# A change to a kernel

A Trainium2 kernel in raw Bass. Each change is traced through the code before it is run; then its result is given, and at the end why.

## The inputs

From the reference program:

~~~python
D_MODEL = 1024
BATCH = 1
SEQ = 128
DEPTH = 2
DEC_BATCH = 1
DEC_SEQ = 128
PAST_LEN = 128
GRID_W = 64
HD = 64
A_HEADS = 8
A_KV_HEADS = 2
A_GROUP = A_HEADS // A_KV_HEADS
WINDOW = 128
BLK = 128
B_HEADS = 4
B_HD = 64
C_HEADS = 8
C_NOPE = 64
C_ROPE = 32
C_V = 64
Q_LORA = 256
KV_LORA = 128
BRANCH_A = A_HEADS * HD
BRANCH_B = B_HEADS * 2 * B_HD
BRANCH_C = C_HEADS * C_V
IN_SPLITS = (A_HEADS * HD, A_KV_HEADS * HD, A_KV_HEADS * HD,
             B_HEADS * 2 * B_HD, B_HEADS * 2 * B_HD, B_HEADS * 2 * B_HD,
             Q_LORA, KV_LORA, C_ROPE, 3 * D_MODEL)
IN_COLS = sum(IN_SPLITS)
N_EXPERTS = 64
TOP_K = 6
N_GROUPS = 8
TOPK_GROUPS = 4
F_EXPERT = 256
F_SHARED = 256
ROUTED_SCALE = 2.5
QBLK = 128
ROPE_BASE = 10000.0
EPS = 1e-6
NEG = -1e30
kernel_name = "hybrid_diffusion_prefix_trunk_step"
~~~

The reference program's inputs, by name, type and shape:

~~~text
x_prompt: float32 [1, 128, 1024]
x_sample: float32 [1, 128, 1024]
cache_swa_k: float32 [1, 2, 128, 2, 64]
cache_swa_v: float32 [1, 2, 128, 2, 64]
cache_dif_k: float32 [1, 2, 128, 4, 2, 64]
cache_dif_v: float32 [1, 2, 128, 4, 128]
cache_mla_ckv: float32 [1, 2, 128, 128]
cache_mla_kpe: float32 [1, 2, 128, 32]
c: float32 [1, 1024]
c_ctx: float32 [1024]
w_mod: float32 [2, 1024, 6144]
b_mod: float32 [2, 6144]
norm_attn_pre: float32 [2, 1024]
norm_attn_post: float32 [2, 1024]
norm_ffn_pre: float32 [2, 1024]
norm_ffn_post: float32 [2, 1024]
w_in: float32 [2, 1024, 5792]
swa_sink: float32 [2, 8]
dif_lq1: float32 [2, 64]
dif_lk1: float32 [2, 64]
dif_lq2: float32 [2, 64]
dif_lk2: float32 [2, 64]
dif_subln: float32 [2, 128]
mla_q_norm: float32 [2, 256]
mla_w_uq: float32 [2, 256, 768]
mla_kv_norm: float32 [2, 128]
mla_w_ukv: float32 [2, 128, 1024]
w_branch_a: float32 [2, 512, 1024]
w_branch_b: float32 [2, 512, 1024]
w_branch_c: float32 [2, 512, 1024]
w_out: float32 [2, 1024, 1024]
router_w: float32 [2, 1024, 64]
router_bias: float32 [2, 64]
moe_w_gate: float32 [2, 64, 1024, 256]
moe_w_up: float32 [2, 64, 1024, 256]
moe_w_down: float32 [2, 64, 256, 1024]
shared_w_gate: float32 [2, 1024, 256]
shared_w_up: float32 [2, 1024, 256]
shared_w_down: float32 [2, 256, 1024]
~~~

## The kernel

This version passes the check below. Parts that the changes do not touch are left out, as marked.

~~~python
import math
from contextlib import ExitStack
import numpy as np
import concourse.bass as bass
from concourse import mybir
from concourse.bass import ds
F32 = mybir.dt.float32
I32 = mybir.dt.int32
U32 = mybir.dt.uint32
ALU = mybir.AluOpType
ACT = mybir.ActivationFunctionType
X = mybir.AxisListType.X
P = 128
D = 1024
KC = D // P
T = 256
DEPTH = 2
GRID_W = 64
ROPE_BASE = 10000.0
EPS = 1e-6
A_HEADS, A_KV, HD = 8, 2, 64
B_HEADS = 4
C_HEADS, C_NOPE, C_ROPE, C_V = 8, 64, 32, 64
C_QK = C_NOPE + C_ROPE
Q_LORA, KV_LORA = 256, 128
N_EXPERTS, N_GROUPS, TOP_K, TOPK_GROUPS, F_EXPERT = 64, 8, 6, 4, 256
ROUTED_SCALE = 2.5
CAP = 64
ROUNDS_OF_8 = CAP // 8
HALF = D // 2
ROW = HALF + N_EXPERTS
TABLE_ROWS = 2 * T
XG = 4
QA, KA, VA = 0, 512, 640
QD, KD, VD = 768, 1280, 1792
QC, KVC, KPE, GL = 2304, 2560, 2688, 2720
RING_SLOTS = 12
LOADS = 60
EXPERT_LOADS = 3 * N_EXPERTS
ROUNDS = LOADS // RING_SLOTS
PASS_ROUNDS = EXPERT_LOADS // RING_SLOTS
MOD_BATCH = 4
L_MOD = (0, 4, 10, 16, 22, 28)
L_QA, L_KVA, L_QD, L_KD, L_VD, L_QC = (8, 9), 14, (15, 20), (21, 26), (27, 32), 33
L_GL01, L_UQ, L_GL, L_BR, L_OUT, L_SH = 34, 36, 37, 47, 53, 57
Z_JOBS, Z_QC, Z_KVC, Z_GL = 23, 9, 10, 11
PREP_JOBS = 25
NORMS = 7
SQ_PARTS = (4, 1, 1, 1, 4, 4, 4)
UNITS = 18
XR = 2 * KC
VECTOR_STEPS = 249
PASS_STEPS = 16
TAIL_STEPS = 12
ATT = [(br, t, g) for br in "ABC" for t, n in ((0, 2), (1, 4)) for g in range(n)]
def projections_out(job):
    return job + 1 + (job >= 2) + (job >= Z_KVC)
def rope_tables(dim, rows, first):
# ... lines 59 to 62 left out
    cos, sin, swap = np.ones((P, P), np.float32), np.zeros((P, P), np.float32), np.zeros((P, P), np.float32)
# ... lines 64 to 67 left out
        cos[r], sin[r] = np.cos(angle), np.sin(angle)
# ... lines 69 to 73 left out
CONSTS = ("ident", "ones", "cos_ab", "sin_ab", "swap_ab", "cos_c", "sin_c", "swap_c")
def constants():
    tables = [np.eye(P, dtype=np.float32), np.ones((P, P), np.float32)]
    tables += rope_tables(HD, P, 0)
    tables += rope_tables(C_ROPE, C_QK, C_NOPE)
    tables.append(np.tile(T - np.arange(T, dtype=np.float32), (P, 1)))
    tables.append((TABLE_ROWS + np.arange(P) // CAP).astype(np.float32)[:, None])
    lam = [[0.8 - 0.6 * math.exp(-0.3 * l), 1.0 - (0.8 - 0.6 * math.exp(-0.3 * l))] for l in range(DEPTH)]
    return np.concatenate(tables, axis=1), np.array(lam, np.float32)
def hybrid_layers(nc, a, o):
    with ExitStack() as ctx:
        def sb(name, shape, dt=F32):
            return ctx.enter_context(nc.sbuf_tensor(name, shape, dt))
        def sem(name):
            return ctx.enter_context(nc.semaphore(name))
        PS = ctx.enter_context(nc.psum_tensor("PS", [P, 8, 512], F32))
# ... lines 90 to 92 left out
        cst = {n: const[:, i * P:(i + 1) * P] for i, n in enumerate(CONSTS)}
# ... lines 94 to 118 left out
        table = nc.dram_tensor("h2_table", (TABLE_ROWS, ROW), F32, kind="Internal").ap()
        region = sb("region", [P, 23584])
        def view(at, *dims):
            n = math.prod(dims)
            v = region[:, at:at + n]
            if len(dims) == 2:
                return v.rearrange("p (a b) -> p a b", a=dims[0])
            if len(dims) == 3:
                return v.rearrange("p (a b c) -> p a b c", a=dims[0], b=dims[1])
            return v
# ... lines 129 to 139 left out
        qA = view(8192, 4, T)
        qB = view(9216, 4, T)
        qC = view(10240, C_HEADS, T)
        kA = view(12288, 384)
        kB = view(12672, B_HEADS, 384)
        kC = view(14208, C_HEADS, 384)
        vA = view(17280, 3, P)
        vB = view(17664, 3, 512)
        vC = view(19200, 3, 512)
        mod_rows = view(19200, 3, 512)
        sq_lora = view(19200, 3, T)
        prob = view(20736, 2, 512)
        probT = view(21760, 2, 512)
        rope_t = view(20736, 512)
        lam_in = view(21248, 4, HD)
        lam_t = view(21504, 2, HD)
        qcn = view(21760, 2, T)
# ... lines 157 to 187 left out
        r_most, r_np = view(2794, 1), view(2795, 1)
        def norm_scratch(at, n):
            return [region[:, at + i * n:at + (i + 1) * n] for i in range(3)]
        ring_in = [sem(f"ring_in{i}") for i in range(RING_SLOTS)]
# ... lines 192 to 198 left out
        mod_done, mod_staged, mod_tr, mod_read, mod_ready = (
            sem("mod_done"), sem("mod_staged"), sem("mod_tr"), sem("mod_read"), sem("mod_ready"))
        sq_ready, ssq_ready, ssq_read, lora_ready = (
            sem("sq_ready"), sem("ssq_ready"), sem("ssq_read"), sem("lora_ready"))
        hn_ready, h_ready = sem("hn_ready"), sem("h_ready")
        z_done, z_ev = sem("z_done"), sem("z_ev")
        gate_ready = sem("gate_ready")
        prep_done, prep_ev = sem("prep_done"), sem("prep_ev")
# ... lines 207 to 224 left out
        vector_step = sem("vector_step")
# ... lines 226 to 231 left out
        def at_layer(ap, l):
            return ap[ds(l, 1)]
        def slot_cols(n, width):
            return ring[:, n % RING_SLOTS, 0:KC * width].rearrange("p (k n) -> p k n", k=KC)
        def wide(n):
            return ring[:, n % RING_SLOTS, :].rearrange("p (k n) -> p k n", k=4)
        def down_slot(n):
            return ring[:, n % RING_SLOTS, :].rearrange("p (f n) -> p f n", f=2)
        def apart(engine):
            engine.sem_inc(taken, 1)
# ... lines 242 to 247 left out
                def load(n, dst, src, base=rounds):
                    sp.wait_ge(ring_free, (base + n // RING_SLOTS) * RING_SLOTS + n % RING_SLOTS + 1)
                    sp.dma_start(dst, src).then_inc(ring_in[n % RING_SLOTS], 16)
                def load_block(n):
                    load(n, ring[:, n % RING_SLOTS, :], blocks[ds(l, 1), n].rearrange("o p w -> p (o w)"))
                for n in range(LOADS):
                    load_block(n)
                def load_expert(n, e, part, base):
                    load(n, ring[:, n % RING_SLOTS, :], expert_blocks[ds(l, 1), ds(e, 1), part].rearrange("o e p w -> p (o e w)"), base)
                def experts_pass(base):
                    def load_gate_up(n, e, base=base):
                        load_expert(n, e, 0, base)
                        load_expert(n + 1, e, 1, base)
                    def load_down(n, e, base=base):
                        load_expert(n, e, 2, base)
# ... lines 263 to 283 left out
        def _(pool):
# ... lines 285 to 294 left out
            with pool.Fori(0, DEPTH) as l:
# ... lines 296 to 312 left out
                pool.dma_start(st_kpe[:, 0:C_NOPE], at_layer(a["cache_mla_ckv"][0], l)[:, :, 0:C_NOPE].rearrange("o s d -> s (o d)")).then_inc(caches_in, 16)
                pool.dma_start(st_kpe[:, C_NOPE:C_QK], at_layer(a["cache_mla_kpe"][0], l).rearrange("o s d -> s (o d)")).then_inc(caches_in, 16)
                pool.dma_start(vA[:, 2, :], at_layer(a["cache_swa_v"][0], l).rearrange("o s h d -> s (o h d)")).then_inc(caches_in, 16)
                pool.dma_start(vB[:, 2, :], at_layer(a["cache_dif_v"][0], l).rearrange("o s h d -> s (o h d)")).then_inc(caches_in, 16)
                pool.dma_start(w_kvk.rearrange("p k n -> p (k n)"), at_layer(a["w_kvk"], l).rearrange("o p n -> p (o n)")).then_inc(weights_in, 16)
                pool.dma_start(w_ukv.rearrange("p h n -> p (h n)"), at_layer(a["mla_w_ukv"], l).rearrange("o p n -> p (o n)")).then_inc(weights_in, 16)
                pool.wait_ge(z_ev, l * projections_out(Z_JOBS - 1) + projections_out(8))
                apart(pool)
                pool.dma_start(at_layer(o["swa_v"][0], l).rearrange("o s h d -> s (o h d)"), vA[:, 0, :]).then_inc(state_out, 16)
                pool.dma_start(at_layer(o["dif_v"][0], l).rearrange("o s h d -> s (o h d)"), vB[:, 0, :]).then_inc(state_out, 16)
                pool.wait_ge(prep_ev, l * PREP_JOBS + 14)
                apart(pool)
                pool.dma_start(at_layer(o["dif_k"][0], l).rearrange("o s h m d -> s (o h m d)"), state[:, 0:512]).then_inc(state_out, 16)
# ... lines 326 to 364 left out
        def _(pe):
            stage = view(0, 2, D)
            crow = view(2048, D)
            def transpose(out, in_, n=P):
                return pe.transpose(out, in_, ident[0:n, 0:n])
# ... lines 370 to 382 left out
            with pe.Fori(0, DEPTH) as l:
                before_l = pe.snap(passes, min_val=0, max_val=8)
                rounds = pe.snap(l * ROUNDS + before_l * PASS_ROUNDS)
                def arrived(n, base=None):
                    count = (rounds if base is None else base) + (n // RING_SLOTS + 1)
                    pe.wait_ge(ring_in[n % RING_SLOTS], count * 16)
                def sum_squares(n, src, chunks, out, frees=0):
                    before_n = sum(SQ_PARTS[:n])
                    for c in range(chunks):
                        if SQ_PARTS[n] == 4 and c % 2 == 0:
                            pe.wait_ge(sq_ready, l * sum(SQ_PARTS) + (before_n + c // 2 + 1))
                        elif SQ_PARTS[n] == 1 and c == 0:
                            pe.wait_ge(sq_ready, l * sum(SQ_PARTS) + (before_n + 1))
                        last = pe.matmul(out, ones, src[:, c, :], start=(c == 0), stop=(c == chunks - 1))
                        if c == 0 and frees:
                            release(last, frees)
                    return last
                def release(first, loads=1):
                    first.then_inc(ring_free, loads)
                MOD_BANK = (1, 5, 6)
                def mod_batch(batch, frees=0):
                    group, half = divmod(batch, 2)
                    for g in range(MOD_BATCH):
                        arrived(L_MOD[batch] + g)
                    for k in range(KC):
                        for g in range(MOD_BATCH):
                            w = slot_cols(L_MOD[batch] + g, 256)
                            last = pe.matmul(PS[32 * g:32 * g + 32, MOD_BANK[group], half * 256:half * 256 + 256], condT[:, k, :], w[:, k, :],
                                             start=(k == 0), stop=(k == KC - 1), skip_group_check=True)
                            if k == 0 and g == 0 and frees:
                                release(last, frees)
                            if k == KC - 1 and (half == 0 or g < 3):
                                release(last)
                    if half:
                        last.then_inc(mod_done, 1)
                def mod_transposes(group):
                    pe.wait_ge(mod_staged, l * 3 + group + 1)
                    for q_ in range(4):
                        last = transpose(PS[:, MOD_BANK[group], q_ * P:(q_ + 1) * P], mod_rows[:, group, q_ * P:(q_ + 1) * P])
                    last.then_inc(mod_tr, 1)
# ... lines 423 to 429 left out
                def cached_keys():
                    pe.wait_ge(caches_in, (l + 1) * 7 * 16)
                    for h in range(4):
                        last = transpose(PS[:, 2, h * P:(h + 1) * P], st_kb[:, h * P:(h + 1) * P])
                    last.then_inc(prep_done, 1)
                    transpose(PS[:, 3, 0:P], st_ka)
                    transpose(PS[:, 3, P:2 * P], st_ckv)
                    transpose(PS[0:C_QK, 3, 2 * P:3 * P], st_kpe).then_inc(prep_done, 1)
                def bank_emptied(j):
                    if j >= 2:
                        pe.wait_ge(z_ev, l * projections_out(Z_JOBS - 1) + projections_out(j - 2))
                def project(j, n, releases=1):
                    arrived(n)
                    bank_emptied(j)
                    w = slot_cols(n, 256)
                    for m in range(2):
                        for k in range(KC):
                            last = pe.matmul(PS[:, j % 2, m * T:(m + 1) * T], w[:, k, m * P:(m + 1) * P], hT[:, k, :],
                                             start=(k == 0), stop=(k == KC - 1))
                            if m == 0 and k == 0 and releases:
                                release(last)
                    last.then_inc(z_done, 1)
# ... lines 452 to 472 left out
                        last = pe.matmul(PS[:, 0, T + t * P:T + (t + 1) * P], hT[:, k, t * P:(t + 1) * P], w[:, k, P:2 * P],
                                         start=(k == 0), stop=(k == KC - 1))
                last.then_inc(z_done, 1)
                project(3, L_QD[0])
                mod_batch(3, frees=1)
                cached_keys()
                project(4, L_QD[1])
                project(5, L_KD[0])
                pe.wait_ge(mod_read, l * 3 + 1)
                mod_batch(4, frees=1)
                mod_transposes(1)
                project(6, L_KD[1], 0)
                def project_rows(j, n):
                    arrived(n)
                    bank_emptied(j)
                    w = slot_cols(n, 256)
                    for t in range(2):
                        for k in range(KC):
                            last = pe.matmul(PS[:, j % 2, t * T:(t + 1) * T], hT[:, k, t * P:(t + 1) * P], w[:, k, :],
                                             start=(k == 0), stop=(k == KC - 1))
                            if t == 0 and k == 0:
                                release(last)
                    last.then_inc(z_done, 1)
                project_rows(7, L_VD[0])
                mod_batch(5, frees=1)
                project_rows(8, L_VD[1])
                mod_transposes(2)
                project(Z_QC, L_QC)
                pe.wait_ge(weights_in, (l + 1) * 2 * 16)
                bank_emptied(Z_KVC)
                for k in range(KC):
                    last = pe.matmul(PS[:, 0, 0:T], w_kvk[:, k, 0:P], hT[:, k, :], start=(k == 0), stop=(k == KC - 1))
                    if k == 0:
                        release(last)
                for k in range(KC):
                    last = pe.matmul(PS[0:C_QK, 0, T:2 * T], w_kvk[:, k, C_NOPE:C_NOPE + C_QK], hT[:, k, :],
                                     start=(k == 0), stop=(k == KC - 1))
                last.then_inc(z_done, 1)
                def gate_job(g):
                    project(Z_GL + g, L_GL01 + g if g < 2 else L_GL + g - 2, g > 0)
                def projected(j):
                    pe.wait_ge(z_ev, l * projections_out(Z_JOBS - 1) + projections_out(j))
                def prep_bank(i):
                    if i >= 5:
                        pe.wait_ge(prep_ev, l * PREP_JOBS + i - 4)
                    return 2 + i % 5
                gate_job(0)
                pe.wait_ge(mod_read, l * 3 + 3)
                projected(6)
                for i, src in ((2, qA[:, :, P:T]), (3, qB[:, :, P:T]), (4, kB[:, :, P:T])):
                    b = prep_bank(i)
                    pe.matmul(PS[:, b, :], cst["swap_ab"], src, start=True, stop=True).then_inc(prep_done, 1)
                projected(Z_KVC)
                b = prep_bank(5)
                pe.matmul(PS[:, b, 0:P], cst["swap_ab"], kA[:, P:T], start=True, stop=True)
                pe.matmul(PS[0:C_QK, b, P:T], cst["swap_c"][0:C_QK, 0:C_QK], kC[0:C_QK, 0, P:T], start=True, stop=True).then_inc(prep_done, 1)
                b = prep_bank(6)
                for h in range(4):
                    last = transpose(PS[:, b, h * P:(h + 1) * P], kB[:, h, 0:P])
                last.then_inc(prep_done, 1)
                sum_squares(1, sq_lora, 2, PS[:, 7, 0:T]).then_inc(ssq_ready, 1)
                gate_job(1)
                pe.wait_ge(ssq_read, l * NORMS + 2)
                pe.wait_ge(sq_ready, l * sum(SQ_PARTS) + sum(SQ_PARTS[:3]))
                pe.matmul(PS[:, 7, 0:T], ones, sq_lora[:, 2, :], start=True, stop=True).then_inc(ssq_ready, 1)
                arrived(L_UQ)
                pe.wait_ge(lora_ready, l * 2 + 1)
                w = ring[:, L_UQ % RING_SLOTS, 0:2 * C_HEADS * C_QK].rearrange("p (k n) -> p k n", k=2)
                for i in range(4):
                    b = prep_bank(7 + i)
                    for h in range(2):
                        for k in range(2):
                            last = pe.matmul(PS[0:C_QK, b, h * T:(h + 1) * T], w[:, k, (2 * i + h) * C_QK:(2 * i + h + 1) * C_QK],
                                             qcn[:, k, :], start=(k == 0), stop=(k == 1))
                            if i == 0 and h == 0 and k == 0:
                                release(last)
                    last.then_inc(prep_done, 1)
                project(Z_GL + 2, L_GL)
                for i in range(2):
                    b = prep_bank(11 + i)
                    pe.wait_ge(prep_ev, l * PREP_JOBS + 9 + 2 * i)
                    pe.matmul(PS[0:C_QK, b, :], cst["swap_c"][0:C_QK, 0:C_QK], qC[0:C_QK, 4 * i:4 * i + 4, P:T],
                              start=True, stop=True).then_inc(prep_done, 1)
                pe.wait_ge(lora_ready, l * 2 + 2)
                b = prep_bank(13)
                transpose(PS[:, b, 0:P], kA[:, 0:P])
                transpose(PS[:, b, P:2 * P], ckvT[:, 0:P])
                transpose(PS[:, b, 2 * P:2 * P + C_QK], kC[0:C_QK, 0, 0:P], C_QK).then_inc(prep_done, 1)
                gate_job(3)
                for h in range(C_HEADS):
                    b = prep_bank(14 + h)
                    pe.matmul(PS[0:C_NOPE, b, 0:384], w_ukv[:, h, 0:C_NOPE], ckvT, start=True, stop=True).then_inc(prep_done, 1)
                for t in range(3):
                    b = prep_bank(22 + t)
                    pe.matmul(PS[:, b, :], ckvT[:, t * P:(t + 1) * P], w_ukv[:, :, C_NOPE:C_NOPE + C_V],
                              start=True, stop=True).then_inc(prep_done, 1)
                def scores(u):
                    br, t, g = ATT[u]
                    b = 2 + 2 * (u % 2)
                    q0, k0, kn = t * P, t * P, P + t * P
                    if u < 2:
                        pe.wait_ge(prep_ev, l * PREP_JOBS + PREP_JOBS)
                    else:
                        pe.wait_ge(prob_exp, (l * UNITS + u - 1) * 4)
# ... lines 577 to 593 left out
                def transposes(u):
                    br = ATT[u][0]
                    pe.wait_ge(prob_ready, l * UNITS + u + 1)
                    if u >= 1:
                        pe.wait_ge(probT_ready, l * UNITS + u)
                    for i in range(2 if br == "B" else 4):
                        last = transpose(PS[:, 6, i * P:(i + 1) * P], prob[:, u % 2, i * P:(i + 1) * P])
                    last.then_inc(prob_tr, 1)
# ... lines 602 to 720 left out
                    def gate_up(e, part):
                        n = part if e == 0 else 2 + 3 * (e - 1) + part
                        arrived(n, base)
                        w = ring[:, n % RING_SLOTS, :].rearrange("p (k f c) -> p k f c", k=4, f=2)
                        for k in range(4):
                            for f in range(2):
                                last = pe.matmul(PS[f * CAP:(f + 1) * CAP, e % 2, 0:2 * P], xe[:, e % 2, 2 * k + part, :], w[:, k, f, :],
                                                 start=(part == 0 and k == 0), stop=(part == 1 and k == 3), skip_group_check=True)
                                if k == 0 and f == 0 and (part == 1 or e == 1):
                                    release(last)
                        if part == 1:
                            last.then_inc(gu_done, 1)
                    def transpose_hidden(e):
                        pe.wait_ge(hid_ready, done + (e + 1))
                        transpose(PS[:, e % 2, 2 * P:3 * P], hid_rows[:, e % 2, :]).then_inc(hid_tr, 1)
# ... lines 736 to 749 left out
                    def transpose_inputs(e, frees=0):
                        pe.wait_ge(xg_in[e % XG], q * (16 * N_EXPERTS // XG) + 16 * (e // XG + 1))
                        if e >= 1:
                            pe.wait_ge(xe_ready, done + e)
                        for c in range(4):
                            last = transpose(PS[:, 3, c * P:(c + 1) * P], xg[:, e % XG, c * P:(c + 1) * P])
                            if c == 0 and frees:
                                release(last)
                        last.then_inc(xe_tr, 1)
                    def combine(e, frees=0):
                        pe.wait_ge(og_ready, done + (e + 1))
                        pe.wait_ge(hot_ready, done + (e + 1))
                        for c in range(4):
                            for half in range(2):
                                ch = 4 * half + c
                                rows = slice(half * CAP, (half + 1) * CAP)
                                last = pe.matmul(PS[:, 4 + ch // 2, (ch % 2) * T:(ch % 2 + 1) * T], og[rows, e % 2, c * P:(c + 1) * P],
                                                 hot[rows, e % 2, :], start=False, stop=True, skip_group_check=True)
                                if c == 0 and half == 0 and frees:
                                    release(last)
                        last.then_inc(comb_done, 1)
# ... lines 771 to 803 left out
        def _(act):
            def bank(b):
                return PS[:, b, :]
            def halves(b):
                return b.rearrange("p (m t) -> p m t", m=2)
            act.wait_ge(start_tr, 5)
# ... lines 810 to 812 left out
            with act.Fori(0, DEPTH) as l:
                before_l = act.snap(passes, min_val=0, max_val=8)
                def squares(dst, src):
                    act.activation(dst, src, ACT.Square).then_inc(sq_ready, 1)
                def squares_in_parts(dst, src, part_ready):
                    for part in range(4):
                        part_ready(part)
                        squares(dst[:, 2 * part:2 * part + 2, :], src[:, 2 * part:2 * part + 2, :])
                def modulate(call, dst, scale, shift):
                    act.wait_ge(mod_ready, l * 2 + call + 1)
                    for c in range(KC):
                        act.wait_ge(hn_ready, l * 2 * KC + call * KC + c + 1)
                        for t in range(2):
                            act.activation(dst[:, c, t * P:(t + 1) * P], dst[:, c, t * P:(t + 1) * P], ACT.Identity,
                                           scale=scale[:, c, t:t + 1], bias=shift[:, c, t:t + 1]).then_inc(h_ready, 1)
                def projected(j):
                    act.wait_ge(z_done, l * Z_JOBS + j + 1)
                    return bank(j % 2)
                squares_in_parts(sq_x, xT, lambda part: act.wait_ge(x_ready, l * XR + 4 * (part + 1)))
                act.wait_ge(x_ready, (l + 1) * XR)
                def stage_mod(group):
                    act.wait_ge(mod_done, l * 3 + group + 1)
                    act.activation(mod_rows[:, group, :], bank((1, 5, 6)[group]), ACT.Copy).then_inc(mod_staged, 1)
                stage_mod(0)
                modulate(0, hT, pre1, modT[:, 0:KC, :])
                for j in range(2):
                    act.activation(qA[:, 2 * j:2 * j + 2, :], halves(projected(j)), ACT.Copy).then_inc(z_ev, 1)
                b = projected(2)
                act.activation(kA[:, 0:T], b[:, 0:T], ACT.Copy).then_inc(z_ev, 1)
                act.activation(vA[:, 0:2, :], halves(b[:, T:2 * T]), ACT.Copy).then_inc(z_ev, 1)
                for j in (3, 4):
                    if j == 4:
                        stage_mod(1)
                    act.activation(qB[:, 2 * j - 6:2 * j - 4, :], halves(projected(j)), ACT.Copy).then_inc(z_ev, 1)
                for j in (5, 6):
                    act.activation(kB[:, 2 * j - 10:2 * j - 8, 0:T], halves(projected(j)), ACT.Copy).then_inc(z_ev, 1)
                for j in (7, 8):
                    if j == 8:
                        stage_mod(2)
                    act.activation(vB[:, 0:2, (j - 7) * T:(j - 6) * T], halves(projected(j)), ACT.Copy).then_inc(z_ev, 1)
                act.activation(qcT, halves(projected(Z_QC)), ACT.Copy).then_inc(z_ev, 1)
                b = projected(Z_KVC)
                act.activation(kvcT, b[:, 0:T], ACT.Copy).then_inc(z_ev, 1)
                act.activation(kC[0:C_QK, 0, 0:T], b[0:C_QK, T:2 * T], ACT.Copy).then_inc(z_ev, 1)
                act.wait_ge(z_ev, l * projections_out(Z_JOBS - 1) + projections_out(Z_KVC))
                act.wait_ge(mod_tr, l * 3 + 3)
                squares(sq_lora[:, 0:2, :], qcT)
                squares(sq_lora[:, 2, :], kvcT)
                act.wait_ge(lam_dot, l + 1)
                act.activation(lame[:, 0:2], lame[:, 2:4], ACT.Exp).then_inc(lam_exp, 1)
                def gate_exp(g):
                    act.activation(gates[:, 2 * g:2 * g + 2, :], halves(projected(Z_GL + g)), ACT.Exp, scale=-1.0).then_inc(z_ev, 1)
                for g in range(4):
                    gate_exp(g)
                def exponentiate(u):
# ... lines 868 to 881 left out
                def copy_probT(u):
                    n = 2 if ATT[u][0] == "B" else 4
                    act.wait_ge(prob_tr, l * UNITS + u + 1)
                    if u >= 2:
                        act.wait_ge(pv_done, l * UNITS + u - 1)
                    act.activation(probT[:, u % 2, 0:n * P], PS[:, 6, 0:n * P], ACT.Copy).then_inc(probT_ready, 1)
                act.wait_ge(prep_ev, l * PREP_JOBS + PREP_JOBS)
                for s in range(UNITS + 1):
                    if s < UNITS:
# ... lines 891 to 898 left out
                for j in range(4):
                    act.wait_ge(wout_done, l * 4 + j + 1)
                    act.activation(aT[:, 2 * j:2 * j + 2, :], halves(bank(4 + j)), ACT.Copy).then_inc(a_ready, 1)
                    act.wait_ge(a_ready, l * 4 + j + 1)
                    squares(sq_a[:, 2 * j:2 * j + 2, :], aT[:, 2 * j:2 * j + 2, :])
# ... lines 904 to 907 left out
                for j in range(4):
                    t, half = divmod(j, 2)
                    act.wait_ge(htok_tr, l * 4 + j + 1)
                    act.activation(h2x[:, t, half, 0:HALF], bank(4 + j), ACT.Copy).then_inc(htok_ready, 1)
                act.wait_ge(shared_gu, l * 2 + 1)
                act.activation(ssig, halves(bank(1)), ACT.Tanh, scale=0.5).then_inc(shared_tanh, 1)
# ... lines 914 to 919 left out
                    def take_inputs(e):
                        act.wait_ge(xe_tr, done + (e + 1))
                        act.activation(xe[:, e % 2].rearrange("p k s -> p (k s)"), bank(3), ACT.Copy).then_inc(xe_ready, 1)
                    def half_tanh(e):
                        act.wait_ge(gu_done, done + (e + 1))
                        if e >= 2:
                            act.wait_ge(hid_ready, done + (e - 1))
                        act.activation(th[:, e % 2, :], PS[:, e % 2, 0:P], ACT.Tanh, scale=0.5).then_inc(tanh_ready, 1)
                    def take_out(e):
                        act.wait_ge(down_done, done + (e + 1))
                        if e >= 2:
                            act.wait_ge(comb_done, done + (e - 1))
                        act.activation(og[:, e % 2, :], bank(2), ACT.Copy).then_inc(og_ready, 1)
# ... lines 933 to 950 left out
        def _(dve):
            ve = nc.vector
            class Chain:
                def __init__(self, semaphore, base):
                    self.semaphore, self.base, self.n = semaphore, base, 0
                def __call__(self, ins, own=False):
                    self.add(ins)
                    dve.wait_ge(self.semaphore, self.base + self.n)
                    if own:
                        apart(dve)
                def add(self, ins):
                    self.n += 1
                    ins.then_inc(self.semaphore, 1)
# ... lines 964 to 976 left out
            with dve.Fori(0, DEPTH) as l:
                before_l = dve.snap(passes, min_val=0, max_val=8)
                step = Chain(vector_step, l * VECTOR_STEPS)
                def per_column(v, shape, axis):
                    return v.unsqueeze(axis).broadcast_to(shape)
                def rstd(n, src, channels, scratch):
                    var, y, t = scratch
                    dve.wait_ge(ssq_ready, l * NORMS + n + 1)
                    ve.tensor_scalar(var, src, 1.0 / channels, EPS, ALU.mult, ALU.add).then_inc(ssq_read, 1)
                    dve.wait_ge(ssq_read, l * NORMS + n + 1)
                    step(ve.tensor_scalar(t.bitcast(I32), var.bitcast(I32), 1, None, ALU.arith_shift_right))
                    step(ve.tensor_scalar(y.bitcast(I32), t.bitcast(I32), -1.0, float(0x5F3759DF), ALU.mult, ALU.add))
                    for _ in range(3):
                        step(ve.scalar_tensor_tensor(out=t, in0=y, scalar=-0.5, in1=y, op0=ALU.mult, op1=ALU.mult))
                        step(ve.tensor_tensor(t, t, var, ALU.mult))
                        step(ve.scalar_tensor_tensor(out=y, in0=t, scalar=1.5, in1=y, op0=ALU.add, op1=ALU.mult))
                    return y
                def normalise_x(n, dst, src, scratch):
                    r = rstd(n, src, D, scratch)
                    for c in range(KC):
                        ve.tensor_tensor(dst[:, c, :], xT[:, c, :], r, ALU.mult).then_inc(hn_ready, 1)
                def add_normalised(n, a_, src, post, scratch, done):
                    r = rstd(n, src, D, scratch)
                    step(ve.tensor_tensor(a_, a_, per_column(r, [P, KC, T], 1), ALU.mult))
                    add_scaled(a_, post, done)
                def add_scaled(a_, post, done):
                    for c in range(KC):
                        for t in range(2):
                            xs_ = xT[:, c, t * P:(t + 1) * P]
                            ve.scalar_tensor_tensor(out=xs_, in0=a_[:, c, t * P:(t + 1) * P], scalar=post[:, c, t:t + 1], in1=xs_,
                                                    op0=ALU.mult, op1=ALU.add).then_inc(done, 1)
# ... lines 1008 to 1014 left out
                def gain(c0, n=KC):
                    return per_column(parT[:, c0:c0 + n], [P, n, 2], 2)
                def mod_add(group):
                    dve.wait_ge(mod_tr, l * 3 + group + 1)
                    src = PS[:, (1, 5, 6)[group], :].rearrange("p (a b g r) -> p a g b r", a=2, b=2, g=4)
                    for a_ in range(2):
                        m = 16 * group + 8 * a_
                        dst = modT[:, m:m + 8, :].rearrange("p (g b) t -> p g b t", b=2)
                        bias = parT[:, m:m + 8].rearrange("p (g b) -> p g b", b=2).unsqueeze(3).broadcast_to([P, 4, 2, 2])
                        ins = ve.tensor_tensor(dst, src[:, a_, :, :, 0:2], bias, ALU.add)
                        if a_ == 0:
                            step(ins)
                        else:
                            ins.then_inc(mod_read, 1)
                    dve.wait_ge(mod_read, l * 3 + group + 1)
                mod_add(0)
                ve.scalar_tensor_tensor(out=pre1[:], in0=modT[:, 8:16, :], scalar=1.0, in1=gain(48), op0=ALU.add, op1=ALU.mult).then_inc(mod_ready, 1)
                def prep(i):
                    dve.wait_ge(prep_done, l * PREP_JOBS + i + 1)
                    return PS[:, 2 + i % 5, :]
                b = prep(0)
                ve.tensor_copy(kB[:, :, T:T + P], b.rearrange("p (h s) -> p h s", h=4)).then_inc(prep_ev, 1)
                b = prep(1)
                step(ve.tensor_copy(kA[:, T:T + P], b[:, 0:P]))
                step(ve.tensor_copy(ckvT[:, T:T + P], b[:, P:2 * P]))
                ve.tensor_copy(kC[C_NOPE:C_QK, :, T:T + P], per_column(b[C_NOPE:C_QK, 2 * P:3 * P], [C_ROPE, C_HEADS, P], 1)).then_inc(prep_ev, 1)
                dve.wait_ge(lam_loaded, (l + 1) * 4 * 16)
                step(ve.tensor_tensor(lam_t, lam_in[:, 0:2, :], lam_in[:, 2:4, :], ALU.mult))
                ve.reduce_sum(lame[:, 2:4], lam_t, X).then_inc(lam_dot, 1)
                mod_add(1)
                mod_add(2)
                step(ve.scalar_tensor_tensor(out=pre2[:], in0=modT[:, 32:40, :], scalar=1.0, in1=gain(64), op0=ALU.add, op1=ALU.mult))
                step(ve.tensor_tensor(post2[:], modT[:, 40:48, :], gain(72), ALU.mult))
                ve.tensor_tensor(post1[:], modT[:, 16:24, :], gain(56), ALU.mult).then_inc(mod_ready, 1)
                dve.wait_ge(lam_exp, l + 1)
                step(ve.tensor_tensor(lame[:, 2:3], lame[:, 1:2], lame[:, 0:1], ALU.subtract))
                step(ve.tensor_tensor(lame[:, 3:4], lame[:, 2:3], lamc[:, 0:1], ALU.subtract))
                def rotate(dst, swapped, cos, sin, tmp):
                    step(ve.tensor_tensor(tmp, swapped, sin, ALU.mult))
                    step(ve.tensor_tensor(dst, dst, cos, ALU.mult))
                    return ve.tensor_tensor(dst, dst, tmp, ALU.add)
                rope4 = rope_t.rearrange("p (h s) -> p h s", h=4)
                for i, dst in ((2, qA), (3, qB), (4, kB)):
                    b = prep(i).rearrange("p (h s) -> p h s", h=4)
                    rotate(dst[:, :, P:T], b, per_column(cst["cos_ab"], [P, 4, P], 1), per_column(cst["sin_ab"], [P, 4, P], 1), rope4).then_inc(prep_ev, 1)
                    dve.wait_ge(prep_ev, l * PREP_JOBS + i + 1)
                b = prep(5)
                step(rotate(kA[:, P:T], b[:, 0:P], cst["cos_ab"], cst["sin_ab"], rope_t[:, 0:P]))
                rk = slice(C_NOPE, C_QK)
                step(rotate(kC[rk, 0, P:T], b[rk, P:T], cst["cos_c"][rk, :], cst["sin_c"][rk, :], rope_t[rk, P:T]))
                ve.tensor_copy(kC[rk, 1:C_HEADS, 0:T], kC[rk, 0:1, 0:T].broadcast_to([C_ROPE, C_HEADS - 1, T])).then_inc(prep_ev, 1)
                b = prep(6)
                ve.tensor_copy(state[:, 0:512], b).then_inc(prep_ev, 1)
                r = rstd(1, PS[:, 7, 0:T], Q_LORA, norm_scratch(19968, T))
                step(ve.scalar_tensor_tensor(out=qcn[:, 0, :], in0=qcT[:, 0, :], scalar=parT[:, 80:81], in1=r, op0=ALU.mult, op1=ALU.mult))
                ve.scalar_tensor_tensor(out=qcn[:, 1, :], in0=qcT[:, 1, :], scalar=parT[:, 81:82], in1=r, op0=ALU.mult, op1=ALU.mult).then_inc(lora_ready, 1)
                dve.wait_ge(lora_ready, l * 2 + 1)
                r = rstd(2, PS[:, 7, 0:T], KV_LORA, norm_scratch(19968, T))
                ve.scalar_tensor_tensor(out=ckvT[:, 0:T], in0=kvcT, scalar=parT[:, 82:83], in1=r, op0=ALU.mult, op1=ALU.mult).then_inc(lora_ready, 1)
                for i in range(4):
                    b = prep(7 + i)
                    ve.tensor_copy(qC[0:C_QK, 2 * i:2 * i + 2, :], b[0:C_QK, :].rearrange("p (h t) -> p h t", h=2)).then_inc(prep_ev, 1)
                dve.wait_ge(prep_ev, l * PREP_JOBS + 11)
                qk = slice(0, C_QK)
                for i in range(2):
                    b = prep(11 + i)[qk].rearrange("p (h s) -> p h s", h=4)
                    rotate(qC[qk, 4 * i:4 * i + 4, P:T], b, per_column(cst["cos_c"][qk, :], [C_QK, 4, P], 1),
                           per_column(cst["sin_c"][qk, :], [C_QK, 4, P], 1), rope4[qk]).then_inc(prep_ev, 1)
                    dve.wait_ge(prep_ev, l * PREP_JOBS + 12 + i)
                b = prep(13)
                step(ve.tensor_copy(state[:, 512:768], b[:, 0:2 * P]))
                ve.tensor_copy(state[:, 768:800], b[:, 2 * P + C_NOPE:2 * P + C_QK]).then_inc(prep_ev, 1)
                for h in range(C_HEADS):
                    b = prep(14 + h)
                    ve.tensor_copy(kC[0:C_NOPE, h, :], b[0:C_NOPE, 0:384]).then_inc(prep_ev, 1)
                for t in range(3):
                    b = prep(22 + t)
                    ve.tensor_copy(vC[:, t, :], b).then_inc(prep_ev, 1)
                def finish_gate(g):
                    dve.wait_ge(z_ev, l * projections_out(Z_JOBS - 1) + projections_out(Z_GL + g))
                    v = gates[:, 2 * g:2 * g + 2, :]
                    step(ve.tensor_scalar(v, v, 1.0, None, ALU.add))
                    ve.reciprocal(v, v).then_inc(gate_ready, 1)
# ... lines 1098 to 1132 left out
                def heads_out(u):
                    br, t, g = ATT[u]
                    dve.wait_ge(pv_done, l * UNITS + u + 1)
                    q_ = {"A": qA, "B": qB, "C": qC}[br]
                    if t == 0:
                        ins = ve.tensor_copy(q_[:, 2 * g:2 * g + 2, 0:P], PS[:, 7, 0:T].rearrange("p (h s) -> p h s", h=2))
                    else:
                        ins = ve.tensor_copy(q_[:, g, P:T], PS[:, 7, 0:P])
                    ins.then_inc(o_ready, 1)
# ... lines 1142 to 1170 left out
                FAR = 3.0e38
# ... lines 1172 to 1249 left out
                    def hidden(e):
                        dve.wait_ge(tanh_ready, done + (e + 1))
                        ve.scalar_tensor_tensor(out=act_g, in0=th[:, e % 2, :], scalar=1.0, in1=PS[:, e % 2, 0:P],
                                                op0=ALU.add, op1=ALU.mult).then_inc(expert_step, 1)
                        dve.wait_ge(expert_step, done + (e + 1))
                        ve.scalar_tensor_tensor(out=hid_rows[:, e % 2, :], in0=PS[:, e % 2, P:2 * P], scalar=xg[:, e % XG, HALF + e:HALF + e + 1],
                                                in1=act_g, op0=ALU.mult, op1=ALU.mult).then_inc(hid_ready, 1)
                    def spread(e):
                        if e >= 2:
                            dve.wait_ge(comb_done, done + (e - 1))
                        ve.tensor_scalar(hot[:, e % 2, :], tokkey, keyT[:, e:e + 1], None, ALU.is_equal).then_inc(hot_ready, 1)
                    def copy_hidden(e):
                        dve.wait_ge(hid_tr, done + (e + 1))
                        ve.tensor_copy(hid[:, e % 2, :], PS[:, e % 2, 2 * P:3 * P]).then_inc(hidT_ready, 1)
# ... lines 1264 to 1273 left out
def rows_by_partition(w):
    rows, n = w.shape[-2:]
    lead = w.shape[:-2]
    v = w.reshape(*lead, rows // P, P, n)
    return np.ascontiguousarray(np.moveaxis(v, -3, -2)).reshape(*lead, P, rows // P * n)
# ... lines 1279 to 1281 left out
        def put(n, matrix):
            packed = rows_by_partition(matrix)
            out[l, n, :, :packed.shape[-1]] = packed
# ... lines 1285 to 1308 left out
def pack_experts(w):
    def halves_of(name):
        return w[name].reshape(DEPTH, N_EXPERTS, 2, 4, P, 2, P)
    gate_up = np.stack([halves_of("moe_w_gate"), halves_of("moe_w_up")], axis=6)
    gate_up = gate_up.transpose(0, 1, 2, 4, 3, 5, 6, 7).reshape(DEPTH, N_EXPERTS, 2, P, 2048)
    down = rows_by_partition(w["moe_w_down"]).reshape(DEPTH, N_EXPERTS, 1, P, 2048)
    return np.ascontiguousarray(np.concatenate([gate_up, down], axis=2))
_INS = ["x_prompt", "x_sample", "cache_swa_k", "cache_swa_v", "cache_dif_k", "cache_dif_v", "cache_mla_ckv",
# ... lines 1317 to 1319 left out
_OUTS = {"y_prompt": (1, P, D), "y_sample": (1, P, D), "swa_k": (1, DEPTH, P, A_KV, HD), "swa_v": (1, DEPTH, P, A_KV, HD),
         "dif_k": (1, DEPTH, P, B_HEADS, 2, HD), "dif_v": (1, DEPTH, P, B_HEADS, 2 * HD), "ckv": (1, DEPTH, P, KV_LORA),
         "kpe": (1, DEPTH, P, C_ROPE)}
def kernel(**inputs):
# ... lines 1324 to 1333 left out
    ins = {name: nc.dram_tensor(f"in_{name}", v.shape, mybir.dt.from_np(v.dtype), kind="ExternalInput").ap()
           for name, v in arrays.items()}
    outs = {name: nc.dram_tensor(f"out_{name}", shape, F32, kind="ExternalOutput").ap() for name, shape in _OUTS.items()}
# ... lines 1337 to 1340 left out
~~~

## The check

Each version is built for the chip and then run in the instruction-level simulator with its race detector on. The run must end, and the outputs must be finite and agree with the reference within bounds. A version can fail by a data race, a semaphore race, a deadlock, NaN or inf, wrong values, a read of memory that it has not written, or a refusal by the build. The simulator fills memory that was never written with NaN and refuses most reads of bytes that still belong to an earlier tile.

## Change 1, to the kernel above

~~~diff
--- before.py
+++ after.py
@@ -41,9 +41,9 @@
 PASS_ROUNDS = EXPERT_LOADS // RING_SLOTS
 MOD_BATCH = 4
 L_MOD = (0, 4, 10, 16, 22, 28)
-L_QA, L_KVA, L_QD, L_KD, L_VD, L_QC = (8, 9), 14, (15, 20), (21, 26), (27, 32), 33
+L_QA, L_KVA, L_QD, L_KD, L_QC, L_VD = (8, 9), 14, (15, 20), (21, 26), 27, (32, 33)
 L_GL01, L_UQ, L_GL, L_BR, L_OUT, L_SH = 34, 36, 37, 47, 53, 57
-Z_JOBS, Z_QC, Z_KVC, Z_GL = 23, 9, 10, 11
+Z_JOBS, Z_QC, Z_KVC, Z_VD, Z_GL = 23, 7, 8, 9, 11
 PREP_JOBS = 25
 NORMS = 7
 SQ_PARTS = (4, 1, 1, 1, 4, 4, 4)
@@ -147,7 +147,7 @@
         vB = view(17664, 3, 512)
         vC = view(19200, 3, 512)
         mod_rows = view(19200, 3, 512)
-        sq_lora = view(19200, 3, T)
+        sq_lora = view(10240, 3, T)
         prob = view(20736, 2, 512)
         probT = view(21760, 2, 512)
         rope_t = view(20736, 512)
@@ -316,7 +316,7 @@
                 pool.dma_start(vB[:, 2, :], at_layer(a["cache_dif_v"][0], l).rearrange("o s h d -> s (o h d)")).then_inc(caches_in, 16)
                 pool.dma_start(w_kvk.rearrange("p k n -> p (k n)"), at_layer(a["w_kvk"], l).rearrange("o p n -> p (o n)")).then_inc(weights_in, 16)
                 pool.dma_start(w_ukv.rearrange("p h n -> p (h n)"), at_layer(a["mla_w_ukv"], l).rearrange("o p n -> p (o n)")).then_inc(weights_in, 16)
-                pool.wait_ge(z_ev, l * projections_out(Z_JOBS - 1) + projections_out(8))
+                pool.wait_ge(z_ev, l * projections_out(Z_JOBS - 1) + projections_out(Z_VD + 1))
                 apart(pool)
                 pool.dma_start(at_layer(o["swa_v"][0], l).rearrange("o s h d -> s (o h d)"), vA[:, 0, :]).then_inc(state_out, 16)
                 pool.dma_start(at_layer(o["dif_v"][0], l).rearrange("o s h d -> s (o h d)"), vB[:, 0, :]).then_inc(state_out, 16)
@@ -476,8 +476,17 @@
                 project(3, L_QD[0])
                 mod_batch(3, frees=1)
                 cached_keys()
+                def projected(j):
+                    pe.wait_ge(z_ev, l * projections_out(Z_JOBS - 1) + projections_out(j))
+                def swap_heads(i, src, job):
+                    projected(job)
+                    if i > 2:
+                        pe.wait_ge(prep_ev, l * PREP_JOBS + i)
+                    pe.matmul(PS[:, 7, :], cst["swap_ab"], src, start=True, stop=True).then_inc(prep_done, 1)
                 project(4, L_QD[1])
+                swap_heads(2, qA[:, :, P:T], 1)
                 project(5, L_KD[0])
+                swap_heads(3, qB[:, :, P:T], 4)
                 pe.wait_ge(mod_read, l * 3 + 1)
                 mod_batch(4, frees=1)
                 mod_transposes(1)
@@ -493,11 +502,8 @@
                             if t == 0 and k == 0:
                                 release(last)
                     last.then_inc(z_done, 1)
-                project_rows(7, L_VD[0])
-                mod_batch(5, frees=1)
-                project_rows(8, L_VD[1])
-                mod_transposes(2)
                 project(Z_QC, L_QC)
+                swap_heads(4, kB[:, :, P:T], 6)
                 pe.wait_ge(weights_in, (l + 1) * 2 * 16)
                 bank_emptied(Z_KVC)
                 for k in range(KC):
@@ -508,20 +514,15 @@
                     last = pe.matmul(PS[0:C_QK, 0, T:2 * T], w_kvk[:, k, C_NOPE:C_NOPE + C_QK], hT[:, k, :],
                                      start=(k == 0), stop=(k == KC - 1))
                 last.then_inc(z_done, 1)
+                mod_batch(5)
+                project_rows(Z_VD, L_VD[0])
+                mod_transposes(2)
                 def gate_job(g):
-                    project(Z_GL + g, L_GL01 + g if g < 2 else L_GL + g - 2, g > 0)
-                def projected(j):
-                    pe.wait_ge(z_ev, l * projections_out(Z_JOBS - 1) + projections_out(j))
+                    project(Z_GL + g, L_GL01 + g if g < 2 else L_GL + g - 2)
                 def prep_bank(i):
                     if i >= 5:
                         pe.wait_ge(prep_ev, l * PREP_JOBS + i - 4)
                     return 2 + i % 5
-                gate_job(0)
-                pe.wait_ge(mod_read, l * 3 + 3)
-                projected(6)
-                for i, src in ((2, qA[:, :, P:T]), (3, qB[:, :, P:T]), (4, kB[:, :, P:T])):
-                    b = prep_bank(i)
-                    pe.matmul(PS[:, b, :], cst["swap_ab"], src, start=True, stop=True).then_inc(prep_done, 1)
                 projected(Z_KVC)
                 b = prep_bank(5)
                 pe.matmul(PS[:, b, 0:P], cst["swap_ab"], kA[:, P:T], start=True, stop=True)
@@ -530,12 +531,16 @@
                 for h in range(4):
                     last = transpose(PS[:, b, h * P:(h + 1) * P], kB[:, h, 0:P])
                 last.then_inc(prep_done, 1)
+                pe.wait_ge(prep_ev, l * PREP_JOBS + 5)
                 sum_squares(1, sq_lora, 2, PS[:, 7, 0:T]).then_inc(ssq_ready, 1)
-                gate_job(1)
+                project_rows(Z_VD + 1, L_VD[1])
                 pe.wait_ge(ssq_read, l * NORMS + 2)
                 pe.wait_ge(sq_ready, l * sum(SQ_PARTS) + sum(SQ_PARTS[:3]))
                 pe.matmul(PS[:, 7, 0:T], ones, sq_lora[:, 2, :], start=True, stop=True).then_inc(ssq_ready, 1)
+                gate_job(0)
+                gate_job(1)
                 arrived(L_UQ)
+                pe.wait_ge(mod_read, l * 3 + 3)
                 pe.wait_ge(lora_ready, l * 2 + 1)
                 w = ring[:, L_UQ % RING_SLOTS, 0:2 * C_HEADS * C_QK].rearrange("p (k n) -> p k n", k=2)
                 for i in range(4):
@@ -846,18 +851,16 @@
                     act.activation(qB[:, 2 * j - 6:2 * j - 4, :], halves(projected(j)), ACT.Copy).then_inc(z_ev, 1)
                 for j in (5, 6):
                     act.activation(kB[:, 2 * j - 10:2 * j - 8, 0:T], halves(projected(j)), ACT.Copy).then_inc(z_ev, 1)
-                for j in (7, 8):
-                    if j == 8:
-                        stage_mod(2)
-                    act.activation(vB[:, 0:2, (j - 7) * T:(j - 6) * T], halves(projected(j)), ACT.Copy).then_inc(z_ev, 1)
                 act.activation(qcT, halves(projected(Z_QC)), ACT.Copy).then_inc(z_ev, 1)
                 b = projected(Z_KVC)
                 act.activation(kvcT, b[:, 0:T], ACT.Copy).then_inc(z_ev, 1)
                 act.activation(kC[0:C_QK, 0, 0:T], b[0:C_QK, T:2 * T], ACT.Copy).then_inc(z_ev, 1)
                 act.wait_ge(z_ev, l * projections_out(Z_JOBS - 1) + projections_out(Z_KVC))
-                act.wait_ge(mod_tr, l * 3 + 3)
                 squares(sq_lora[:, 0:2, :], qcT)
                 squares(sq_lora[:, 2, :], kvcT)
+                stage_mod(2)
+                for j in range(2):
+                    act.activation(vB[:, 0:2, j * T:(j + 1) * T], halves(projected(Z_VD + j)), ACT.Copy).then_inc(z_ev, 1)
                 act.wait_ge(lam_dot, l + 1)
                 act.activation(lame[:, 0:2], lame[:, 2:4], ACT.Exp).then_inc(lam_exp, 1)
                 def gate_exp(g):
@@ -1031,7 +1034,7 @@
                 ve.scalar_tensor_tensor(out=pre1[:], in0=modT[:, 8:16, :], scalar=1.0, in1=gain(48), op0=ALU.add, op1=ALU.mult).then_inc(mod_ready, 1)
                 def prep(i):
                     dve.wait_ge(prep_done, l * PREP_JOBS + i + 1)
-                    return PS[:, 2 + i % 5, :]
+                    return PS[:, 7 if 2 <= i <= 4 else 2 + i % 5, :]
                 b = prep(0)
                 ve.tensor_copy(kB[:, :, T:T + P], b.rearrange("p (h s) -> p h s", h=4)).then_inc(prep_ev, 1)
                 b = prep(1)
@@ -1041,7 +1044,19 @@
                 dve.wait_ge(lam_loaded, (l + 1) * 4 * 16)
                 step(ve.tensor_tensor(lam_t, lam_in[:, 0:2, :], lam_in[:, 2:4, :], ALU.mult))
                 ve.reduce_sum(lame[:, 2:4], lam_t, X).then_inc(lam_dot, 1)
+                def rotate(dst, swapped, cos, sin, tmp):
+                    step(ve.tensor_tensor(tmp, swapped, sin, ALU.mult))
+                    step(ve.tensor_tensor(dst, dst, cos, ALU.mult))
+                    return ve.tensor_tensor(dst, dst, tmp, ALU.add)
+                rope4 = rope_t.rearrange("p (h s) -> p h s", h=4)
+                def rotate_heads(i, dst):
+                    b = prep(i).rearrange("p (h s) -> p h s", h=4)
+                    rotate(dst[:, :, P:T], b, per_column(cst["cos_ab"], [P, 4, P], 1), per_column(cst["sin_ab"], [P, 4, P], 1), rope4).then_inc(prep_ev, 1)
+                    dve.wait_ge(prep_ev, l * PREP_JOBS + i + 1)
+                rotate_heads(2, qA)
+                rotate_heads(3, qB)
                 mod_add(1)
+                rotate_heads(4, kB)
                 mod_add(2)
                 step(ve.scalar_tensor_tensor(out=pre2[:], in0=modT[:, 32:40, :], scalar=1.0, in1=gain(64), op0=ALU.add, op1=ALU.mult))
                 step(ve.tensor_tensor(post2[:], modT[:, 40:48, :], gain(72), ALU.mult))
@@ -1049,15 +1064,6 @@
                 dve.wait_ge(lam_exp, l + 1)
                 step(ve.tensor_tensor(lame[:, 2:3], lame[:, 1:2], lame[:, 0:1], ALU.subtract))
                 step(ve.tensor_tensor(lame[:, 3:4], lame[:, 2:3], lamc[:, 0:1], ALU.subtract))
-                def rotate(dst, swapped, cos, sin, tmp):
-                    step(ve.tensor_tensor(tmp, swapped, sin, ALU.mult))
-                    step(ve.tensor_tensor(dst, dst, cos, ALU.mult))
-                    return ve.tensor_tensor(dst, dst, tmp, ALU.add)
-                rope4 = rope_t.rearrange("p (h s) -> p h s", h=4)
-                for i, dst in ((2, qA), (3, qB), (4, kB)):
-                    b = prep(i).rearrange("p (h s) -> p h s", h=4)
-                    rotate(dst[:, :, P:T], b, per_column(cst["cos_ab"], [P, 4, P], 1), per_column(cst["sin_ab"], [P, 4, P], 1), rope4).then_inc(prep_ev, 1)
-                    dve.wait_ge(prep_ev, l * PREP_JOBS + i + 1)
                 b = prep(5)
                 step(rotate(kA[:, P:T], b[:, 0:P], cst["cos_ab"], cst["sin_ab"], rope_t[:, 0:P]))
                 rk = slice(C_NOPE, C_QK)
@@ -1065,12 +1071,13 @@
                 ve.tensor_copy(kC[rk, 1:C_HEADS, 0:T], kC[rk, 0:1, 0:T].broadcast_to([C_ROPE, C_HEADS - 1, T])).then_inc(prep_ev, 1)
                 b = prep(6)
                 ve.tensor_copy(state[:, 0:512], b).then_inc(prep_ev, 1)
-                r = rstd(1, PS[:, 7, 0:T], Q_LORA, norm_scratch(19968, T))
+                r = rstd(1, PS[:, 7, 0:T], Q_LORA, norm_scratch(11008, T))
                 step(ve.scalar_tensor_tensor(out=qcn[:, 0, :], in0=qcT[:, 0, :], scalar=parT[:, 80:81], in1=r, op0=ALU.mult, op1=ALU.mult))
                 ve.scalar_tensor_tensor(out=qcn[:, 1, :], in0=qcT[:, 1, :], scalar=parT[:, 81:82], in1=r, op0=ALU.mult, op1=ALU.mult).then_inc(lora_ready, 1)
                 dve.wait_ge(lora_ready, l * 2 + 1)
-                r = rstd(2, PS[:, 7, 0:T], KV_LORA, norm_scratch(19968, T))
+                r = rstd(2, PS[:, 7, 0:T], KV_LORA, norm_scratch(11008, T))
                 ve.scalar_tensor_tensor(out=ckvT[:, 0:T], in0=kvcT, scalar=parT[:, 82:83], in1=r, op0=ALU.mult, op1=ALU.mult).then_inc(lora_ready, 1)
+                dve.wait_ge(lora_ready, l * 2 + 2)
                 for i in range(4):
                     b = prep(7 + i)
                     ve.tensor_copy(qC[0:C_QK, 2 * i:2 * i + 2, :], b[0:C_QK, :].rearrange("p (h t) -> p h t", h=2)).then_inc(prep_ev, 1)
~~~

### Trace

1. Hunks in order.
 - Load numbers: `L_QC` becomes 27, `L_VD` becomes (32, 33).
 - Job numbers: QC 7, KVC 8, VD 9 and 10, GL stays 11.
 - `sq_lora` moves from 19200 to 10240, inside `qC`.
 - Pool's V-output wait uses `projections_out(Z_VD + 1)`.
 - PE: `swap_heads` puts preps 2, 3, 4 in bank 7 between projections. `project_rows(7/8)` moves behind KVC. `mod_batch(5)` loses `frees=1`. `gate_job` always releases. The old swap block and its `mod_read` wait go; new waits are `prep_ev` 5 before `sum_squares(1)` and `mod_read` 3 before the UQ loop.
 - ACT: QC and KVC evacuate before VD; the `mod_tr` wait goes; `stage_mod(2)` follows the squares.
 - DVE: `prep` returns bank 7 for 2..4; `rotate_heads` runs around `mod_add(1)`; norm scratch moves to 11008; a wait for `lora_ready` 2 is added.

2. Job numbering. `projections_out` gives 1, 2, 4, 5, 6, 7, 8 for jobs 0..6, then 9 for QC, 11 for KVC, 12 and 13 for jobs 9 and 10, and 25 for job 22. ACT increments: 8 through job 6, `qcT` 9, `kvcT` 10, `kC` 11, `vB` 12 and 13. These agree. Pool waits for 13 at l=0, after `vA` and both `vB` halves. KVC is hard-coded to bank 0, and 8 % 2 = 0; VD takes banks 1 and 0, gate 0 takes bank 1. PE issues jobs 7, 8, 9, 10, 11, matching the `z_done` numbers ACT waits for.

3. Does the release ledger still follow load order? A projection's first matmul frees the load before it.
 - `project(6, 26, 0)` leaves 26 pending, as before.
 - `project(Z_QC, 27)` frees 26. KVC, with no ring load of its own, frees 27. Nothing is pending.
 - `mod_batch(5)` with `frees=0` has half=1, so it frees 28, 29, 30 at `g < 3`; 31 is pending.
 - `project_rows(9, 32)` frees 31, and `project_rows(10, 33)` frees 32.
 - `gate_job(0)` frees 33 with the default, `gate_job(1)` frees 34, UQ frees 35.
 The count neither slips nor runs ahead, and arrivals are consumed in the order 26, 27, 28..31, 32, 33, 34. The packing lines in `pack_blocks` are left out, so that they place matrices by these names is not visible.

4. Bank 7. The swap for prep 2 waits `projected(1)`, z_ev 2: both `qA` halves. Swap 3 waits z_ev 6 and `prep_ev` 3; swap 4 waits z_ev 8 and `prep_ev` 4. DVE increments `prep_ev` on the last add of each rotate, after `step` has waited on the multiply that read the bank, so prep i-1 is out before prep i is written. `sum_squares(1)` then writes bank 7 behind `prep_ev` 5, which covers rotate 4. Could an earlier user still be reading bank 7 at swap 2? The projections need `hT`, which follows norm 0 through `hn_ready` and `h_ready`. In layer 1, `xT` is updated only after the DVE consumed the earlier banks, and `x_ready` precedes the squares. Ordered.

5. `prep_done` order: `cached_keys` gives 1 and 2, the swaps 3, 4, 5, then 6 and 7. DVE consumes prep 0, 1, 2, 3, 4, 5, 6. Matched in both layers through `PREP_JOBS` 25.

6. Banks 2 to 6. Prep 5 (bank 2) waits `prep_ev` 1 and prep 6 (bank 3) waits 2, the evacuations of preps 0 and 1. Prep 7 uses bank 4. Prep 8 uses bank 5 and prep 9 bank 6, the modulation banks of groups 1 and 2. The removed `mod_read` 3 wait has its successor: `pe.wait_ge(mod_read, l * 3 + 3)` stands before the UQ loop. Preps 5 and 6 did not need it. Prep 12 on bank 4 waits `prep_ev` 8, which is prep 7 out. Bank 6 between `mod_batch(4)` and `mod_batch(5)`: jobs use 0 and 1, swaps use 7, transposes use 5. By the Trainium skill's PSUM page a start flag clears bits and not data, so the finished first half survives the second half's start.

7. Possible cycle? Swap 3 needs rotate 2 on DVE. Before it the DVE needs `mod_tr` 1, preps 0 and 1 and `lam_loaded`, none behind swap 3. Swap 4 needs rotate 3, placed before `mod_add(1)`. `mod_add(1)` needs transposes(1), issued before swap 4; they need `stage_mod(1)`, which ACT does after job 3 with `mod_done` 2 already posted. Rotate 4 then gets swap 4.
 `mod_add(2)` needs transposes(2), which need `stage_mod(2)`; ACT has only jobs 7, 8 and the squares before that.
 The DVE then waits `lam_exp`. ACT posts it only after job 10, and PE reaches job 10 having needed `prep_ev` 5, `sq_ready` 5 and z_ev 11, none behind `lam_exp`. After job 10 PE waits `ssq_read` 2, reachable once the DVE passes `lam_exp` and preps 5 and 6, both already posted. No cycle.

8. `sq_lora` at 10240..11008. Does ACT overwrite something live? Its writes follow z_done 9, so `cached_keys` and KVC matmuls are finished. `qC` (10240..12288) is first filled at prep 7. PE's last `sq_lora` read, the `sq_lora[:, 2, :]` matmul, is issued before prep 7's matmuls; the skill's tensor engine page says matmuls complete in program order, and the DVE waits `prep_done` 8. Ordered. Several view declarations are left out, so what else touches 10240 is partly unseen; `w_ukv`, `hT` and `gates` must outlive the `qC` writes and cannot sit there.

9. Scratch at 11008..11776 is also in `qC` and apart from `sq_lora`. The DVE's own reads in rstd 2's consumer precede `qC` writes; the Vector page warns that pipeline order alone is no fence. `dve.wait_ge(lora_ready, l * 2 + 2)` closes this. Between norms 1 and 2, the first `qcn` write is a `step` and the second is covered by `lora_ready` 1.

10. The dropped `mod_tr` wait guarded `sq_lora` against `mod_rows` (19200..20736). With both residents gone from there, only `vC` at prep 22 follows, and `mod_add(2)` already waited `mod_tr` 3. `rope_t` at 20736..21248 touches neither `mod_rows` nor `lam_in` at 21248; its earlier use overlaps staged caches at worst, read before `prep_done` 3.

11. Producer visibility. `squares` follow `act.wait_ge(z_ev, ... Z_KVC)`, 11. `sq_ready` order is x 4 times, lora 5, then 6; PE waits 5 and 6. DVE reads `qcT` and `kvcT` after `ssq_ready`, which follows those squares. Prep 5's `kC` and `kA` follow `projected(Z_KVC)`. Rotating `kB[:, :, P:T]` leaves the transposed `kB[:, h, 0:P]` untouched. The number of `step` calls is unchanged, so 249 holds. `projected` is defined on PE before its first use.

12. Weighing: no fault is found. The riskiest new access is the scratch and `sq_lora` inside `qC`, closed by the added `lora_ready` 2 wait and by `prep_done`; next is bank 7, closed by the `prep_ev` waits. The residual risk lies in unprinted views. The forecast is a pass.

Verdict before the run: it passes the check (chance of passing: 87 in 100).

### Result

The version passed the check. It also gave the right result on a Trainium2 chip.

## Why change 1 passed

A near version failed with a data race:

~~~text
RaceCondition: Single-core race (core 0)
WRITE(region) without proper synchronization with prior op READ(region) which is DVE instruction #93, but this WRITE is only synchronized with DVE instructions through #92.
[cut]
~~~

From that version to this one:

~~~diff
--- before.py
+++ after.py
@@ -1078,4 +1078,5 @@
                 r = rstd(2, PS[:, 7, 0:T], KV_LORA, norm_scratch(11008, T))
                 ve.scalar_tensor_tensor(out=ckvT[:, 0:T], in0=kvcT, scalar=parT[:, 82:83], in1=r, op0=ALU.mult, op1=ALU.mult).then_inc(lora_ready, 1)
+                dve.wait_ge(lora_ready, l * 2 + 2)
                 for i in range(4):
                     b = prep(7 + i)
~~~

The easiest place to break was the new home of the norm scratch. `norm_scratch(11008, T)` puts `y` at 11264..11520, which is exactly head 4 of `qC` (10240 + 4·256). The scaling that writes `ckvT` reads this `y` as `r`, and the third copy in `for i in range(4)` overwrites it with heads 4 and 5.

PE issues those head matmuls after `pe.wait_ge(lora_ready, l * 2 + 1)` only, so `prep_done` does not show that the second norm has finished reading. The added `dve.wait_ge(lora_ready, l * 2 + 2)` does.

The near version lacks only that line. Its message reports a WRITE(region) ordered only through DVE #92 against a DVE READ, #93. The message does not name the lines; the pair is likely the `ckvT` scaling and that third copy.

The rule comes from the message and from the Trainium skill's Vector page: a hazard through memory between two DVE instructions needs a semaphore wait or an explicit drain, and queue order alone does not clear it. The page measures read-after-write, while here the checker applies it to write-after-read.

In the kernel before the change, the scratch at 19968 lay under `vC`. Those copies follow preps that PE issues after its `lora_ready` 2 wait.

Of the other moves, swaps 3 and 4 and `sum_squares(1)` on bank 7 hold by the `prep_ev` waits, and preps 8 and 9 on banks 5 and 6 by `mod_read` 3 before the UQ loop.

The trace in hindsight. Step 9 decided it: it placed the scratch inside `qC` and named the added `lora_ready` 2 wait as the closing line, though it did not work out that `y` is head 4.

Step 10 is false in "With both residents gone from there": of the two it names, only `sq_lora` moved. `mod_rows` stays at 19200..20736, and its order before `vC` rests on `mod_add(2)` waiting for `mod_tr` 3, which the step also gives.

The recounts in steps 2, 3, 6 and 8 hold: z_ev 9, 11, 12, 13 and 25, the release order, and the banks.

Step 3 leaned on left-out packing, step 8 on unprinted views, and step 10 guessed about staged caches. The pass settles those doubts for this version.

To carry over. When scratch is moved under a buffer that the same engine fills later, find the last read of each scratch part and check that a semaphore wait covers that very read before the overlapping write; a producer's wait on an earlier count does not cover it.
